# A change to a kernel

A Trainium2 kernel in raw Bass. Each change is traced through the code before it is run; then its result is given, and at the end why.

## The inputs

From the reference program:

~~~python
D_MODEL = 2048
BATCH = 1
SEQ = 256
DEPTH = 1
MIX_WIDTH = D_MODEL
RWKV_WIDTH = MIX_WIDTH // 2
RWKV_HEAD = 64
RWKV_HEADS = RWKV_WIDTH // RWKV_HEAD
DECAY_LORA = 64
AAA_LORA = 64
GATE_LORA = 160
RWKV_LN_EPS = 64e-5
ATT_WIDTH = MIX_WIDTH - RWKV_WIDTH
ATT_HEAD = 128
ATT_HEADS = ATT_WIDTH // ATT_HEAD
ATT_KV_HEADS = 2
IDX_HEADS = 16
IDX_HEAD = 64
TOPK_MAX = 256
Q_BLOCK = 128
ROPE_THETA = 500000.0
N_MEM = 256
CROSS_HEADS = 4
CROSS_HEAD = 128
D_FF = 4 * D_MODEL
NORM_EPS = 1e-5
RWKV_SPLITS = (RWKV_WIDTH, RWKV_WIDTH, RWKV_WIDTH, DECAY_LORA, AAA_LORA, GATE_LORA)
ATT_SPLITS = (ATT_WIDTH, ATT_KV_HEADS * ATT_HEAD, ATT_KV_HEADS * ATT_HEAD,
              IDX_HEADS * IDX_HEAD, IDX_HEAD, IDX_HEADS)
RWKV_COLS = sum(RWKV_SPLITS)
ATT_COLS = sum(ATT_SPLITS)
IN_COLS = RWKV_COLS + ATT_COLS
CHUNK = 64
N_META = 16
HEAD_DIM = 128
SB_HEADS = 8
FOX_HEADS = 8
SB_WIDTH = SB_HEADS * HEAD_DIM
FOX_WIDTH = FOX_HEADS * HEAD_DIM
MIX_WIDTH_2 = SB_WIDTH + FOX_WIDTH
def setup_inputs(seed=0):
    out = dict(first_inputs(seed))
    for name, value in second_inputs(seed + 1).items():
        if name != "x":
            out[name + "_2"] = value
    return out
def setup_inputs(seed=0):
    import zlib
    import numpy as np
    out = dict(_drawn_inputs(seed))
    spreads = {}
    factors = {'lnx_w': 3.428,
     'lnx_b': 3.432,
     'norm_cross': 7.908,
     'norm_mem': 5.568,
     'fox_q_gain_2': 5.643,
     'fox_k_gain_2': 6.148,
     'sb_out_gain_2': 8.11,
     'fox_out_gain_2': 13.262,
     'norm_ffn_2': 7.985}
    for name, (base, spread) in spreads.items():
        noise = np.random.default_rng([zlib.crc32(name.encode()), seed]).standard_normal(out[name].shape)
        drawn = base * np.exp(spread * noise) if base else spread * noise
        out[name] = jnp.asarray(drawn.astype(out[name].dtype))
    for name, factor in factors.items():
        out[name] = (out[name] * factor).astype(out[name].dtype)
    return out
~~~

## The kernel

This version passes the check below. Parts that the changes do not touch are left out, as marked.

~~~python
import numpy as np
import concourse.bass as bass
from concourse import mybir
from concourse.alu_op_type import AluOpType as ALU
from contextlib import ExitStack
FP32 = mybir.dt.float32
I32 = mybir.dt.int32
U32 = mybir.dt.uint32
FP32R = mybir.dt.float32r
ACT = mybir.ActivationFunctionType
AX = mybir.AxisListType.X
P = 128
D = 2048
SEQ = 256
TILES = SEQ // P
META = 16
CTX = META + SEQ
SLABS = D // P
FF = 4 * D
R_W, R_HEAD = 1024, 64
# ... lines 21 to 24 left out
I_HEADS, I_HEAD = 16, 64
IN_COLS = RWKV_COLS + A_W + 2 * A_KV * A_HEAD + I_HEADS * I_HEAD + I_HEAD + I_HEADS
# ... lines 27 to 41 left out
KI0 = QI0 + I_HEADS * I_HEAD
WI0 = KI0 + I_HEAD
# ... lines 44 to 54 left out
class Product:
    def __init__(self, name, w, k, col0, widths, tok, per_body, lo=META, hi=CTX, row0=0, packed=False, near=False):
# ... lines 57 to 60 left out
        self.tiles = k // (P * SLOT_SLABS)
# ... lines 62 to 80 left out
class Chain:
    def __init__(self, eng, sem):
        self.eng, self.sem, self.n = eng, sem, 0
    def __call__(self, ins):
        self.n += 1
        ins.then_inc(self.sem, 1)
        self.eng.wait_ge(self.sem, self.n)
        return self.n
def build(nc, A, out):
    with ExitStack() as ctx:
        sems = {}
        def sem(name):
            if name not in sems:
                sems[name] = ctx.enter_context(nc.semaphore(name))
            return sems[name]
        TOTAL = 53120
        X0 = 14816
        XN, RING = SLABS * CTX, SLOTS * SLOT_SLABS * CHUNK
        BASE = X0 + 2 * XN
# ... lines 100 to 104 left out
        for name, off, n in (("w_hi", RING, PARTS * CHUNK), ("w_lo", RING + PARTS * CHUNK, PARTS * CHUNK),
                             ("x_hi", X0, XN), ("x_lo", X0 + XN, XN),
# ... lines 107 to 109 left out
            if off > place:
                ctx.enter_context(nc.sbuf_tensor(f"space_{place}", [P, off - place], FP32))
# ... lines 112 to 115 left out
        acc = ctx.enter_context(nc.psum_tensor("acc", [P, 8, CHUNK], FP32))
        top = [0]
        def at(off, *shape):
            n = 1
            for s in shape:
                n *= s
            assert off + n <= TOTAL, (off, n)
            v = zone_all[:, off - BASE:off - BASE + n] if off >= BASE else lasting[:, off:off + n]
            assert off >= BASE or off + n <= BASE
            if len(shape) == 2:
                v = v.rearrange("p (a b) -> p a b", a=shape[0])
            if len(shape) == 3:
                v = v.rearrange("p (a b c) -> p a b c", a=shape[0], b=shape[1])
            return v
# ... lines 130 to 143 left out
        ident = take(P)
# ... lines 145 to 151 left out
        causal = take(TILES, CTX)
# ... lines 153 to 155 left out
        assert top[0] == X0
        xT = (part_at(X0, SLABS, CTX), part_at(X0 + XN, SLABS, CTX))
        top[0] += 2 * XN
        base = top[0]
        assert base == BASE
        bank = lambda k: acc[:, k, :]
# ... lines 162 to 183 left out
        Z = zone
        mem = at(Z, TILES, D)
        mem_sq = at(Z + TILES * D, TILES, D)
        memT = (part_at(Z + TILES * D, SLABS, SEQ), part_at(Z + 2 * TILES * D, SLABS, SEQ))
        xn = at(Z, TILES, D)
        z = Z
# ... lines 190 to 197 left out
        w0 = gate[:, 1]
        logd = [params[:, n] for n in range(TILES)]
        z_gate = [kk_sq, at(zs, R_W)]
        lora_up = at(zs + 6 * R_W, 3, R_W)
        loraT = at(zs + 4 * R_W, 3, SEQ)
        LORA = RWKV_COLS - XW0
        prev_rk, prev_v, prev_lora = at(Z, TILES, 2 * R_W), at(zs + 4 * R_W, TILES, R_W), at(zs + 4 * R_W, TILES, LORA)
        mu_r, mu_k, mu_v, mu_lora = at(zs - 2 * R_W, R_W), at(zs, R_W), at(zs + 6 * R_W, R_W), at(zs + 4 * R_W + TILES * LORA, LORA)
        assert zs + 9 * R_W <= TOTAL and (TILES + 1) * LORA <= R_W
        x_rest = X0 + 3 * R_W + 3 * SEQ
        state = at(x_rest, R_HEADS // 2, R_HEAD)
        lnx = at(x_rest + R_W, 2, R_W)
        n4 = 4 * P
        spots = [X0 + i * n4 for i in range(7)] + [x_rest + 3 * R_W + i * n4 for i in range(3)]
        spots += [zs + i * n4 for i in range(20 - len(spots))]
        assert max(spots) + n4 <= zs + 5 * R_W
        scr = [at(spot, n4) for spot in spots]
# ... lines 215 to 220 stand in the diff
        score = at(z, TILES, SEQ); z += TILES * SEQ
        left = at(z, SEQ); z += SEQ
        unsel = at(z, TILES, SEQ); z += TILES * SEQ
        prob = at(z, 3, 2 * CTX); z += 6 * CTX
        probT = at(z, 2, 4 * P); z += 8 * P
        assert z <= TOTAL, z
        cqT = at(Z + 2 * TILES * R_W, C_HEADS, SEQ)
        co = at(Z + 2 * TILES * R_W + C_HEADS * SEQ, TILES, C_W)
        rel = at(X0, 4, 2, SEQ)
# ... lines 230 to 235 stand in the diff
        keyI = at(z, TILES, P)
        assert max(spots) + n4 <= TOTAL - 4 * (A_HEADS + A_KV) * 16 - TILES * P
        HALF = FF // P // 2
        hidT = (part_at(base, HALF, SEQ), part_at(base + HALF * SEQ, HALF, SEQ))
        z = base + 18144
        hmeta_xn = at(z, D); z += D
        hmeta = at(z, D); z += D
        z = base + 22528
        relu_now, square_now = at(z, 4 * SEQ), at(z + 4 * SEQ, 4 * SEQ); z += 8 * SEQ
        final_gain = at(base + 24624, D)
        head_gains = small[:, 389:391]
        fbias = small[:, 391:392]
        eps_col = small[:, 392:393]
        nmax = small[:, 367:373].rearrange("p (b j) -> p b j", j=2)
        psums = small[:, 373:381].rearrange("p (b j) -> p b j", j=2)
        pinv = small[:, 381:389].rearrange("p (b j) -> p b j", j=2)
        z = base
# ... lines 253 to 274 left out
        assert z <= TOTAL, z
# ... lines 276 to 307 left out
        assert z <= TOTAL, z
        spots = [base + n * D for n in (2, 5, 7, 8)] + [n * D for n in range(4)] + [X0 + n * D for n in range(4)]
        spots += [z] + [base + n * D for n in (3, 4, 6)]
        assert z + D <= TOTAL
# ... lines 312 to 317 left out
        half_slice = lambda hx: slice(hx % 2 * HALF_ROWS, (hx % 2 + 1) * HALF_ROWS)
# ... lines 319 to 348 left out
        tile_full = [sem(f"tile_full{i}") for i in range(SLOTS)]
        hi_ready, lo_ready = sem("hi_ready"), sem("lo_ready")
        slab_used = sem("slab_used")
        acc_free = [sem(f"acc_free{i}") for i in range(8)]
# ... lines 353 to 369 left out
        s_ss, s_var, s_sd, s_rstd, s_xn = (sem(n) for n in (
            "squares_summed", "variance_ready", "deviation_ready", "scale_ready", "normed_ready"))
        s_xd = sem("normed_second_ready")
        s_tr, s_xh, s_xT = sem("transposed"), sem("x_hi_ready"), sem("xT_ready")
        s_const, s_vec, s_act, s_pool = sem("const_ready"), sem("vector_step"), sem("scalar_step"), sem("pool_step")
        s_gain, s_x, s_mem = sem("gain_rows_loaded"), sem("x_loaded"), sem("mem_loaded")
        s_rows0, s_gt, s_gains, s_pos = sem("gain_rows_cleared"), sem("gains_turned"), sem("gains_ready"), sem("positions_loaded")
# ... lines 377 to 385 left out
        g_pe, g_ve, g_ac = sem("group_products"), sem("group_vector"), sem("group_scalar")
# ... lines 387 to 407 left out
        decay_sum = lambda t: acc[:, 4 + 2 * t:6 + 2 * t].rearrange("p a b -> p (a b)")
# ... lines 409 to 415 left out
        s_shift_v, s_shift_lora = sem("shifted_v_loaded"), sem("shifted_lora_loaded")
        s_shift, s_mixed, s_par, s_lora = sem("shifted_loaded"), sem("mixed"), sem("params_loaded"), sem("lora_loaded")
        s_tanh, s_sig, s_lt, s_lT = sem("tanh_done"), sem("gate_sigmoid"), sem("lora_turned"), sem("loraT_ready")
        s_zd, s_ad, s_gd, s_cd = sem("z_done"), sem("a_done"), sem("g_done"), sem("c_done")
        s_zv, s_av, s_ze, s_ae, s_ld, s_kss, s_ksd = (sem(n) for n in (
            "z_biased", "a_biased", "z_sigmoid", "a_sigmoid", "logd_ready", "kk_summed", "kk_root"))
        s_cp, s_ea, s_en, s_kd, s_ep, s_el, s_gate = (sem(n) for n in (
            "c_before", "exp_before", "exp_minus", "key_scaled", "exp_plus", "elementwise", "gate_copied"))
        s_yr0, s_lnx, s_yv, s_ysd, s_yr, s_out = (sem(n) for n in (
            "y_rooted", "lnx_loaded", "y_var", "y_sd", "y_rwkv", "out_written"))
        a_S, a_sm, a_pr, a_T, a_PT, a_O, a_done = (sem(n) for n in (
            "scores_done", "max_ready", "prob_ready", "prob_turned", "probT_ready", "output_done", "output_read"))
        M_DSA, M_CROSS, M_FOX, M_SB = 0, 8, 12, 28
        two_of = lambda m: (m >= M_SB, (m - M_FOX) % 16 // HEADS2, (m - M_FOX) % HEADS2)
        two_nk = lambda m: META + (two_of(m)[1] + 1) * P
        two_bank = lambda m: bank(4 + m % 3)
        two_z = lambda m: two_bank(m)[:, 0:two_nk(m)]
        two_out = lambda m: two_bank(m)[:, 3 * P:4 * P]
        def places(first, second, n, ahead):
            a, b = G[first], G[second]
            if n < 2 * a.slabs + ahead:
                return first, divmod(n, a.slabs)
            return second, divmod(n - 2 * a.slabs, b.slabs)
        def hooks(first, second, calls, ahead=0):
            found = {first: {}, second: {}}
            for n, f in sorted(calls, key=lambda e: e[0]):
                name, key = places(first, second, n, ahead)
                before = found[name].get(key)
                found[name][key] = f if before is None else (lambda f=f, before=before: (before(), f()))
# ... lines 445 to 450 stand in the diff
            "meta_loaded", "const2_ready", "values_turned", "values_read", "logits_done", "logits_biased", "logits_log",
            "cum_ready", "cum_turned", "cum_column"))
        s_lw = sem("logit_weights_split")
        s_fs, s_fp, s_fr, s_fn, s_l, s_fg, s_mg, s_erow = (sem(n) for n in (
            "fox_squares", "fox_sums", "fox_roots", "fox_normed", "stick_log", "gate2_exp", "merged_ready", "expert_rows_loaded"))
        s_sk, s_skT, s_sp, s_sc, s_bs, s_be, s_ix0, s_dot, s_gelu, s_coef, s_hb = (sem(n) for n in (
            "subkeys_turned", "subkeysT_ready", "key_scores_done", "key_scores_read", "best_shifted", "best_exp",
            "experts_ready", "dots_ready", "gelu_done", "coef_ready", "hb_ready"))
        s_diag, s_coefs = sem("diagonals_ready"), sem("coefs_ready")
        rows_full = [sem(f"rows_full{n}") for n in range(PAIRS_OF_ROWS)]
        rows_used = [sem(f"rows_used{n}") for n in range(PAIRS_OF_ROWS)]
        s_hm, s_hid, s_fin, s_fgain = sem("meta_rows_loaded"), sem("hidden_ready"), sem("final_norm"), sem("final_gain_loaded")
        block = ctx.enter_context(nc.Block())
        @block.sync
        def _(sp):
            def load_params():
                chunk_done(sp, G["cross_v"], 0)
# ... lines 468 to 497 left out
            for t in range(TILES):
                for c in range(4):
                    cols = slice(c * CHUNK, (c + 1) * CHUNK)
# ... lines 501 to 504 left out
        def _(pool):
# ... lines 506 to 528 left out
            step(pool.memset(ident, 0.0))
            keep(ident, [[-1, P]], 0, 1, ALU.not_equal, 1.0)
# ... lines 531 to 542 left out
            for m, off in ((causal, 0), (strict, -1)):
                step(pool.memset(m, 0.0))
                for t in range(TILES):
                    keep(m[:, t, META:CTX], [[-1, SEQ]], t * P + off, 1, fill=NEG)
# ... lines 547 to 550 left out
            for m, full in ((tric, tri), (identc, ident)):
                for c in range(2):
                    rows = slice(c * R_HEAD, (c + 1) * R_HEAD)
# ... lines 554 to 567 left out
            for t in range(TILES):
                for col, heads_n, width, half, stride in ((Q0, A_HEADS + A_KV, A_HEAD, 16, 1), (QI0, I_HEADS + 1, I_HEAD, 8, 2)):
                    x = p[:, t, col:col + heads_n * width].rearrange("p (h d) -> p h d", h=heads_n)
                    x1, x2 = x[:, :, 0:half], x[:, :, half:2 * half]
                    sn, cs = (sincos[:, k, t, 0:16:stride].unsqueeze(1).to_broadcast([P, heads_n, half]) for k in range(2))
                    r = [rot[:, k, 0:heads_n * half].rearrange("p (h d) -> p h d", h=heads_n) for k in range(4)]
# ... lines 574 to 579 left out
                step(pool.tensor_scalar(p[:, t, WI0:WI0 + I_HEADS], p[:, t, WI0:WI0 + I_HEADS], (I_HEADS * I_HEAD) ** -0.5, None, ALU.mult))
                pool.tensor_copy(keyI[:, t].rearrange("p (a d) -> p a d", a=2),
                                 p[:, t, KI0:KI0 + I_HEAD].unsqueeze(1).to_broadcast([P, 2, I_HEAD])).then_inc(s_rope, 1)
# ... lines 583 to 588 left out
            bc = lambda x: x.unsqueeze(2).to_broadcast([P, R_HEADS, R_HEAD])
# ... lines 590 to 644 left out
        def _(act):
# ... lines 646 to 690 left out
            def quick_norm(name, g, xn, gain, junk, src=lambda t: h[:, t], twice=False):
# ... lines 692 to 702 left out
                def scale(k):
                    cols = slice(k * CHUNK, (k + 1) * CHUNK)
                    act.activation(xn[:, 0, cols], src(0)[:, cols], ACT.Copy, scale=var[:, col:col + 1]).then_inc(s_xn, 1)
                def round_group(k, t):
# ... lines 707 to 709 left out
                    for j in range(4):
                        last = act.activation(xT[0][:, 4 * k + j, META + t * P:META + (t + 1) * P], src_[:, j], ACT.Copy,
# ... lines 712 to 722 left out
            def round_turned(name, dst, gain, rows=P, tiles=TILES, slabs=SLABS, off=META, some=None, slab0=0, quarter=None):
                for t in some or range(tiles):
                    for k in range(slabs // 4) if quarter is None else (quarter,):
# ... lines 726 to 728 left out
                        cols = slice(off + t * P, off + t * P + rows)
# ... lines 730 to 816 left out
            def read_gates(t):
                act.wait_ge(s_gd, t + 1)
                act.activation(gate[:, t], acc[:, 4 + 2 * t:6 + 2 * t].rearrange("p a b -> p (a b)"), ACT.Copy).then_inc(s_gate, 1)
# ... lines 820 to 837 left out
            for n, (t, q) in enumerate(PAIRS):
# ... lines 839 to 843 left out
                for u in range(2):
                    cols = slice((q + u) * 256, (q + u) * 256 + 256)
# ... lines 846 to 857 left out
                    copy(S_(u, 8), bank(4 * u + 1)).then_inc(g_ac, 1)
                for u in range(2):
                    g_wait(act, n, "w_turned", u, 0)
                    copy(gW(u), pairs2(bank(4 * u)[:, 0:256])).then_inc(g_ac, 1)
            act.wait_ge(s_kturn, 1)
            act.activation(kiT, bank(0)[:, 0:SEQ], ACT.Copy)
            act.activation(kT, bank(1).rearrange("p (k s) -> p k s", k=A_KV), ACT.Copy).then_inc(s_kT2, 1)
            for t in range(TILES):
                act.wait_ge(s_qturn, t + 1)
                act.activation(qiT[:, t], acc[:, 2:4].rearrange("p a (j c) -> p (a j) c", c=P), ACT.Copy)
                act.activation(qT[:, t], acc[:, 4:6].rearrange("p a (j c) -> p (a j) c", c=P), ACT.Copy,
                               scale=A_HEAD ** -0.5).then_inc(s_qT2, 1)
                nk = (t + 1) * P
                for i in range(I_HEADS // 2):
                    m = t * (I_HEADS // 2) + i
                    if m == 14:
                        act.wait_ge(s_yv, TILES)
                        act.activation(yst[:, 1], yst[:, 1], ACT.Sqrt).then_inc(s_yr0, 1)
# ... lines 876 to 882 stand in the diff
                    if pre and m < m0 + n:
                        pre(m)
                    if m0 <= m - 1 < m0 + n:
                        act.wait_ge(a_sm, m)
                        if m - 1 >= 4:
                            act.wait_ge(a_done, m - 4)
                        if m - 1 >= 3:
                            act.wait_ge(a_T, m - 3)
                        exps(m - 1)
                    if m0 <= m - 2:
                        act.wait_ge(a_T, m - 1)
                        if m - 2 >= 2:
                            act.wait_ge(a_O, m - 3)
                        blocks(m - 2)
            def exps_of(src, nk):
                def go(m):
                    for j in range(2):
                        last = act.activation(prob[:, m % 3, j * nk(m):(j + 1) * nk(m)], src(m, j), ACT.Exp,
# ... lines 901 to 920 left out
            sc = lambda m, j: bank(m % 3)[:, j * SEQ:(j + 1) * SEQ]
            attend(M_CROSS, 4, exps_of(sc, lambda m: SEQ), blocks_of(lambda m: 2))
# ... lines 923 to 926 left out
            act.dma_start(hmeta[0:META], A["meta_tokens_2"]).then_inc(s_hm, 16)
            meta_norm = ("meta", lambda t: hmeta[0:META], META, hmeta_xn.unsqueeze(1))
# ... lines 929 to 932 left out
            round_and_read(G["down1"], between={
                (0, 6): lambda: norm_start(*meta_norm), (0, 14): lambda: norm_finish(*meta_norm),
                (1, 12): lambda: round_turned("meta", xT[0], 4, META, 1, off=0)})
# ... lines 936 to 955 left out
            def read_values(v, v_meta, n, n0, b):
                rows = P if n < TILES else META
                dst = v[:, n] if n < TILES else v_meta[0:META]
                act.wait_ge(s_vt, n0 + n + 1)
                act.activation(dst, acc[0:rows, b:b + 2].rearrange("p a c -> p (a c)"), ACT.Copy).then_inc(s_vr, 1)
            def read_half_values(e):
                n, half = e // 2, e % 2
                rows, cols = (P if n < TILES else META), slice(half * CHUNK, (half + 1) * CHUNK)
                act.wait_ge(s_vt, 4 + e)
                act.activation(sv[:, n, cols] if n < TILES else sv_meta[0:META, cols], bank(7)[0:rows], ACT.Copy).then_inc(s_vr, 1)
# ... lines 966 to 1004 left out
            def two_blocks(m):
                n = two_nk(m) - META
                act.wait_ge(a_T, m + 1)
                act.wait_ge(a_O, m - 1)
                act.activation(probT2[0:META, m % 2, 0:P], two_bank(m)[0:META, 0:P], ACT.Copy)
# ... lines 1010 to 1049 left out
            for e, at_ in enumerate((64, 65, 66)):
                calls.append((at_, lambda e=e: round_turned("sb", xT[0], 5, slabs=8, some=(e // 2,), quarter=e % 2)))
# ... lines 1052 to 1064 left out
            def read_scores(c):
                act.wait_ge(s_sp, c + 1)
                b = 4 * (c % 2)
                act.activation(scores[:, :, c * CHUNK:(c + 1) * CHUNK], acc[:, b:b + TILES], ACT.Copy).then_inc(s_sc, 1)
# ... lines 1069 to 1076 left out
            for hx in range(2 * TILES):
# ... lines 1078 to 1081 left out
                for i in range(ROUNDS):
                    for n in BY_PE:
                        if i:
                            act.wait_ge(rows_used[n], sums_round(hx, i))
                        for k in range(2):
                            slot = row_of(hx, i, n, k)
                            last = act.activation(diag[:, n // 2, k], ident, ACT.Copy, scale=coef[:, hx // 2, slot:slot + 1])
# ... lines 1089 to 1092 left out
        def _(dve):
            step = Chain(dve, s_vec)
            TT, TS, STT, RED = dve.tensor_tensor, dve.tensor_scalar, dve.scalar_tensor_tensor, dve.tensor_reduce
# ... lines 1096 to 1108 left out
            def rest_turned(name, dst, gain, rows=P, tiles=TILES, slabs=SLABS, off=META, slab0=0):
                for t in range(tiles):
                    for k in range(slabs // 4):
# ... lines 1112 to 1114 left out
                        cols = slice(off + t * P, off + t * P + rows)
# ... lines 1116 to 1118 left out
                        else:
                            for j in range(4):
                                last = STT(lo[:, j], src[:, j], gains[:, gain, slab0 + 4 * k + j:slab0 + 4 * k + j + 1],
# ... lines 1122 to 1131 left out
            def whole_turns(x, off):
# ... lines 1133 to 1135 left out
                step(STT(rot2, turns_f, -TWO_PI_HI, x, ALU.mult, ALU.add))
                step(STT(rot2, turns_f, -TWO_PI_LO, rot2, ALU.mult, ALU.add))
# ... lines 1138 to 1143 left out
            step(TT(ang, posf.unsqueeze(2).to_broadcast([P, TILES, 16]), invf.unsqueeze(1).to_broadcast([P, TILES, 16]), ALU.mult))
# ... lines 1145 to 1177 left out
            for t in range(TILES):
                step(TT(heads(key_t[:, t]), heads(key_t[:, t]), kss[:, t].unsqueeze(2).to_broadcast([P, R_HEADS, R_HEAD]), ALU.mult))
# ... lines 1180 to 1182 left out
            step(dve.tensor_copy(loraT[:, 0:2], acc[:, 4:6, 0:SEQ]))
# ... lines 1184 to 1194 left out
            for t in range(TILES):
# ... lines 1196 to 1199 left out
                step(STT(tmp, a_, -1.0, params[:, 2], ALU.add, ALU.mult))
                step(STT(k_, tmp, 1.0, k_, ALU.add, ALU.mult))
# ... lines 1202 to 1206 left out
                STT(kk, kk, -1.0, tmp, ALU.mult, ALU.mult).then_inc(s_kd, 1)
# ... lines 1208 to 1214 left out
            m4 = lambda m: m.unsqueeze(1).unsqueeze(1).to_broadcast([P, 2, 2, R_HEAD])
            def pair_of(u, m):
                return acc[:, 4 * u:4 * u + 2, m * P:(m + 1) * P].rearrange("p e (h c) -> p e h c", h=2)
            for n, (t, q) in enumerate(PAIRS):
# ... lines 1219 to 1229 left out
                for u in range(2):
                    g_wait(dve, n, "square", u, 0)
                    TT(four(gRK(u)), acc[:, 4 * u + 2:4 * u + 4, 0:P].rearrange("p e (h c) -> p e h c", h=2), m4(tric),
# ... lines 1233 to 1245 left out
                for c in range(2):
                    rows = slice(64 * c, 64 * c + 64)
                    for u in range(2):
                        g_wait(dve, n, f"sa{c}", u, 0)
                        TT(four(gSA(u))[rows], acc[rows, 4 * u + 2:4 * u + 4, 0:P].rearrange("p e (h c) -> p e h c", h=2),
                           four(gRight(u)[rows, 1]), ALU.add).then_inc(g_ve, 1)
                    for u in range(2):
                        g_wait(dve, n, f"state{c}", u, 0)
                        gs = slice(2 * (q + u), 2 * (q + u) + 2)
                        st = state[:, gs]
                        step(TT(st, st, pairs2(bank(4 * u)[:, 256:384]), ALU.add))
                        TT(st, st, decayC[:, t, gs, c:c + 1].to_broadcast([P, 2, R_HEAD]), ALU.mult).then_inc(g_ve, 1)
                for u in range(2):
                    g_wait(dve, n, "y", u, 0)
                    cols = slice((q + u) * 256, (q + u) * 256 + 256)
                    y = key_t[:, t, cols].rearrange("p (h e c) -> p e h c", h=2, e=2)
                    step(dve.tensor_copy(key_t[:, t, cols], bank(4 * u + 1)[:, 0:256]))
                    TT(y, acc[:, 4 * u + 2:4 * u + 4, 256:384].rearrange("p e (h c) -> p e h c", h=2), y,
                       ALU.add).then_inc(g_ve, 1)
# ... lines 1265 to 1281 stand in the diff
                src = sc
                for r in range(TOPK // 8):
                    step(dve.max(m8, src))
                    step(dve.match_replace(left[:, 0:nk], m8, src, TAKEN))
                    src = left[:, 0:nk]
                un = unsel[:, t, 0:nk]
                step(TS(un, left[:, 0:nk], TAKEN / 2, NEG, ALU.is_gt, ALU.mult))
                step(TT(un, un, causal[:, t, META:META + nk], ALU.add))
            def attend(m0, n, prepare, finish):
                for m in range(m0, m0 + n + 3):
                    if m < m0 + n:
                        dve.wait_ge(a_S, m + 1)
                        if m >= 3:
                            dve.wait_ge(a_T, m - 2)
                            dve.wait_ge(a_pr, m - 2)
                        prepare(m)
                    if m0 <= m - 3:
                        dve.wait_ge(a_O, m - 2)
                        finish(m - 3)
            def finish_of(dst):
                def go(m):
                    step(dve.reciprocal(pinv[:, m % 4], psums[:, m % 4]))
                    TT(dst(m), bank(5 + m % 2)[:, 0:2 * P].rearrange("p (j d) -> p j d", j=2),
                       pinv[:, m % 4].unsqueeze(2).to_broadcast([P, 2, P]), ALU.mult).then_inc(a_done, 1)
                return go
            def dsa_prepare(m):
                t = (m - M_DSA) // 4
                nk = (t + 1) * P
                pr = prob[:, m % 3, 0:2 * nk].rearrange("p (j s) -> p j s", j=2)
                step(TT(pr, bank(m % 3)[:, 0:2 * nk].rearrange("p (j s) -> p j s", j=2),
                        unsel[:, t, 0:nk].unsqueeze(1).to_broadcast([P, 2, nk]), ALU.add))
# ... lines 1313 to 1364 left out
            def quick_norm(name, eps, xn, gain, twice=False):
# ... lines 1366 to 1368 left out
                if twice:
                    TS(var[:, 0:2], ssum[:, 0:2], 1.0 / D, 1e-5, ALU.mult, ALU.add)
                    step(TS(var[:, 2:4], ssum[:, 2:4], 1.0 / D, None, ALU.mult))
                    STT(var[:, 2:4], var[:, 0:2], eps, var[:, 2:4], ALU.mult, ALU.add).then_inc(s_var, 1)
# ... lines 1373 to 1377 left out
                for k in range(4):
                    cols = slice(k * CHUNK, (k + 1) * CHUNK)
                    TS(xn[:, 1, cols], h[:, 1, cols], var[:, col + 1:col + 2], None, ALU.mult).then_inc(s_xd, 1)
                for k in range(4):
                    for t in range(TILES):
# ... lines 1383 to 1385 left out
                        hi, lo = (x[:, 4 * k:4 * k + 4, META + t * P:META + (t + 1) * P] for x in xT)
                        for j in range(4):
                            last = STT(lo[:, j], src[:, j], gains[:, gain, 4 * k + j:4 * k + j + 1],
# ... lines 1389 to 1404 left out
            for half in range(2):
                g = G[f"up{half}"]
# ... lines 1407 to 1422 left out
                if half == 0:
                    add_to_h(G["down0"])
            norm_scale("meta", 1e-6, META)
            add_and_sum(G["down1"], square_now[:, 0:CHUNK], {0: lambda: rest_turned("meta", xT, 4, META, 1, off=0)}, final_gain)
# ... lines 1427 to 1440 left out
            def fox_norm(i):
# ... lines 1442 to 1445 left out
                STT(x, x, head_gains[:, is_k:is_k + 1], root, ALU.mult, ALU.mult).then_inc(s_fn, 1)
            dve.wait_ge(s_lf1, 1)
            lf = logf[0:HEADS2]
            step(STT(lf[:, 2], lf[:, 0], 0.0, lf[:, 1], ALU.min, ALU.subtract))
# ... lines 1450 to 1455 left out
            for c in range(2):
                for k in (2 * c, 2 * c + 1):
                    dve.wait_ge(acc_free[k], G["fox_q"].used0[k] + 2)
                cols = slice(c * 4 * SEQ, (c + 1) * 4 * SEQ)
# ... lines 1460 to 1462 left out
            def two_prepare(m):
                sb, t, hd = two_of(m)
                z, nk = two_z(m), two_nk(m)
# ... lines 1466 to 1468 left out
                if not sb:
                    pr = prob2[:, m % 3, 0:nk]
                    step(STT(pr, z, cumf[:, t, hd:hd + 1], causal[:, t, 0:nk], ALU.add, ALU.add))
                    RED(nmax[:, m % 3, 0:1], pr, AX, ALU.max, negate=True).then_inc(a_sm, 1)
                    return
                a, b, c = (stick[:, m % 3, k, 0:nk] for k in range(3))
                dve.wait_ge(s_l, m - M_SB + 1)
                step(STT(b, z, 0.0, a, ALU.max, ALU.add))
                step(dve.tensor_tensor_scan(c[:, ::-1], b[:, ::-1], seen[:, t, 0:nk][:, ::-1], 0.0, ALU.add, ALU.mult))
                step(TT(b, z, c, ALU.subtract))
                TT(b, b, strict[:, t, 0:nk], ALU.add).then_inc(a_sm, 1)
# ... lines 1480 to 1496 left out
            def gate_heads(c):
                cols = slice(c * CHUNK, (c + 1) * CHUNK)
                for t in range(TILES):
# ... lines 1500 to 1502 left out
                    STT(heads_, heads_, var[:, t:t + 1], fgate[:, t, cols], ALU.mult, ALU.mult).then_inc(s_mg, 1)
            def rest_fox(c):
                for t in range(TILES):
# ... lines 1506 to 1508 left out
                    for j in range(4):
                        last = STT(lo[:, j], src[:, j], gains[:, 5, 8 + 4 * c + j:8 + 4 * c + j + 1],
# ... lines 1511 to 1559 left out
            def choose(t, c):
                hs, ks, js = slice(2 * c, 2 * c + 2), slice(4 * c, 4 * c + 4), slice(2 * c * E_TOP, 2 * (c + 1) * E_TOP)
# ... lines 1562 to 1567 left out
                step(TT(cand, pair[:, hs, 0].unsqueeze(3).to_broadcast(shape), pair[:, hs, 1].unsqueeze(2).to_broadcast(shape), ALU.add))
# ... lines 1569 to 1571 left out
                ins = TT(cw(t)[:, hs], best2[:, t, hs], best2[:, t, hs, 0:1].to_broadcast([P, 2, E_TOP]), ALU.subtract)
# ... lines 1573 to 1578 left out
                for q_ in range(2):
                    at_ = picked[:, 1 + q_, js].rearrange("p (h k) -> p h k", h=2).unsqueeze(3).to_broadcast(shape)
                    step(TT(cand, at_, iota16.unsqueeze(1).unsqueeze(1).to_broadcast(shape), ALU.is_equal))
                    step(TT(cand, cand, lists[:, hs, q_].unsqueeze(2).to_broadcast(shape), ALU.mult))
                    step(RED(picked[:, 1 + q_, js], rows, AX, ALU.add))
                STT(experts[:, t, js], picked[:, 1, js], float(N_KEYS), picked[:, 2, js], ALU.mult, ALU.add).then_inc(s_ix0, 1)
# ... lines 1585 to 1597 left out
            def gates(hx):
                t, hs = hx // 2, slice(4 * (hx % 2), 4 * (hx % 2) + 4)
# ... lines 1600 to 1602 left out
                step(TT(cw(t)[:, hs], cw(t)[:, hs], esum[:, t, hs].unsqueeze(2).to_broadcast([P, 4, E_TOP]), ALU.mult))
# ... lines 1604 to 1610 left out
            def weigh_rows(hx, i):
                t = hx // 2
                for n in BY_DVE:
                    dve.wait_ge(rows_full[n], (sums_round(hx, i) + 1) * 32)
                    for k in range(2):
                        slot = row_of(hx, i, n, k)
                        last = STT(h[:, t], rows_buf[2 * n + k], coef[:, t, slot:slot + 1], h[:, t], ALU.mult, ALU.add)
# ... lines 1618 to 1643 left out
        def _(pe):
# ... lines 1645 to 1683 left out
            def turn(name, is_norm, block_of, rows=P, tiles=TILES, slabs=SLABS, some=None):
                for t in some or range(tiles):
# ... lines 1686 to 1691 left out
                    for k in range(slabs // 4):
                        if group >= 4:
                            pe.wait_ge(s_xT, group - 3)
                        for j in range(4):
                            last = pe.transpose(bank(4 + group % 4)[:, j * rows:(j + 1) * rows],
                                                block_of(t, 4 * k + j), ident[0:rows, 0:rows])
                        last.then_inc(s_tr, 1)
                        group += 1
            def quick_turn(name, g, xn):
                def turn_group(k):
                    for t in range(TILES):
# ... lines 1703 to 1708 left out
                        for j in range(4):
                            s_ = 4 * k + j
                            last = pe.transpose(bank(4 + group % 4)[:, j * P:(j + 1) * P], xn[:, t, s_ * P:(s_ + 1) * P], ident)
# ... lines 1712 to 1724 left out
            pe.transpose(bank(0)[:, 0:P], gain_rows, ident).then_inc(s_gt, 1)
# ... lines 1726 to 1734 left out
            def turn_lora():
                for t in range(TILES):
                    pe.wait_ge(s_tanh, t + 1)
                    pe.transpose(bank(4)[:, t * P:(t + 1) * P], p[:, t, XW0:XW0 + P], ident)
                    pe.wait_ge(s_sig, t + 1)
                    pe.transpose(bank(5)[:, t * P:(t + 1) * P], p[:, t, XG0:XG0 + P], ident)
                    last = pe.transpose(bank(6)[0:LORA_G - P, t * P:(t + 1) * P], p[:, t, XG0 + P:XG0 + LORA_G], ident)
                last.then_inc(s_lt, 1)
            tok = lambda t: slice(t * P, (t + 1) * P)
# ... lines 1744 to 1758 left out
            def lora_g():
                for t in range(TILES):
                    pe.wait_ge(s_av, t + 1)
                    for c in range(2):
                        cols = slice(c * CHUNK, (c + 1) * CHUNK)
# ... lines 1764 to 1782 left out
            chunks = [slice(64 * c, 64 * c + 64) for c in range(2)]
            for n, (t, q) in enumerate(PAIRS):
# ... lines 1785 to 1809 left out
                for u in range(2):
# ... lines 1811 to 1813 left out
                    for b, src in enumerate((key_t, beta_t, p[:, :, R_W:2 * R_W], p[:, :, 0:R_W])):
                        for hp in range(2):
                            first = (q + u) * 256 + hp * P
                            last = pe.transpose(bank(4 * u + 2 + b // 2)[:, (b % 2) * 256 + hp * P:(b % 2) * 256 + (hp + 1) * P],
                                                src[:, t, first:first + P], ident)
# ... lines 1819 to 1865 left out
                for u in range(2):
                    after("solve3", u)
                    for hp in range(2):
                        last = pe.transpose(bank(4 * u)[:, hp * P:(hp + 1) * P], S_(u, 7)[:, hp * P:(hp + 1) * P], ident)
# ... lines 1870 to 1891 left out
                            new = bank(4 * u)[chunks[e], 256 + hp * 64:256 + (hp + 1) * 64]
                            mm(new, B_(u, j)[rows], gSA(u)[rows, j], start=True, stop=False, check=True)
                            last = mm(new, K(u, j)[rows], V(u, j)[rows], start=False, stop=True, check=True)
                        last.then_inc(g_pe, 1)
                for u in range(2):
                    for j in range(4):
                        last = by_chunk(4 * u + 1, j, gRB(u), gSA(u)[:, j], start=False, stop=j == 3, check=True)
                    last.then_inc(g_pe, 1)
            for u in range(2):
                g_wait(pe, len(PAIRS) - 1, "state1", u, 1)
                g_wait(pe, len(PAIRS) - 1, "y", u, 1)
            pe.wait_ge(s_rope, TILES)
            for t in range(TILES):
                pe.transpose(bank(0)[:, t * P:(t + 1) * P], keyI[:, t], ident)
                for k in range(A_KV):
                    last = pe.transpose(bank(1)[:, k * SEQ + t * P:k * SEQ + (t + 1) * P],
                                        p[:, t, K0 + k * P:K0 + (k + 1) * P], ident)
            last.then_inc(s_kturn, 1)
            for t in range(TILES):
                if t:
                    pe.wait_ge(s_qT2, t)
                for k, col in ((2, QI0), (4, Q0)):
                    for i in range(8):
                        last = pe.transpose(bank(k + i // 4)[:, (i % 4) * P:(i % 4 + 1) * P],
                                            p[:, t, col + i * P:col + (i + 1) * P], ident)
                last.then_inc(s_qturn, 1)
# ... lines 1918 to 1932 stand in the diff
                        if m >= 3:
                            pe.wait_ge(a_pr, m - 2)
                        scores_of(m).then_inc(a_S, 1)
                    if m0 <= m - 2 < m0 + n:
                        k = m - 2
                        pe.wait_ge(a_pr, k + 1)
                        if k >= 2:
                            pe.wait_ge(a_PT, k - 1)
                        slot = 0
                        for j in range(heads_n):
                            for off, size in blocks(k):
                                last = pe.transpose(bank(3 + k % 2)[0:size, slot * P:(slot + 1) * P],
                                                    pr_of(k, j)[:, off:off + size], ident)
                                slot += 1
                        last.then_inc(a_T, 1)
                    if m0 <= m - 3:
                        k = m - 3
                        pe.wait_ge(a_PT, k + 1)
                        if k >= 2:
                            pe.wait_ge(a_done, k - 1)
                        nb = len(blocks(k))
                        for j in range(heads_n):
                            for n_, (off, size) in enumerate(blocks(k)):
                                slot = j * nb + n_
                                last = pe.matmul(bank(5 + k % 2)[:, j * P:(j + 1) * P],
                                                 pT_of(k)[0:size, slot * P:(slot + 1) * P], values(k, j, n_),
                                                 start=n_ == 0, stop=n_ == nb - 1)
                        last.then_inc(a_O, 1)
            def dsa_scores(m):
                t, i = (m - M_DSA) // 4, (m - M_DSA) % 4
                nk = (t + 1) * P
                for j in range(2):
                    hd = 2 * i + j
                    last = pe.matmul(bank(m % 3)[:, j * nk:(j + 1) * nk], qT[:, t, hd], kT[:, hd // (A_HEADS // A_KV), 0:nk],
                                     start=True, stop=True)
                return last
            def dsa_values(m, j, n_):
# ... lines 1970 to 1976 stand in the diff
            pe.wait_ge(s_yr, TILES)
            turn("mixed", False, lambda t, s: key_t[:, t, s * P:(s + 1) * P] if s < R_W // P else
                 p[:, t, Q0 + (s - R_W // P) * P:Q0 + (s - R_W // P + 1) * P])
            pe.wait_ge(s_xT, g0["mixed"] + 8)
            product(G["mix"], xT)
            product(G["cross_q"], xT, at_first=quick_turn("cross", G["cross_q"], xn))
            for k in range(4):
                pe.wait_ge(acc_free[k], G["cross_o"].used0[k] + 1)
            def cross_scores(m):
                t, i = (m - M_CROSS) // 2, (m - M_CROSS) % 2
                for j in range(2):
                    last = pe.matmul(bank(m % 3)[:, j * SEQ:(j + 1) * SEQ], cqT[:, 2 * i + j, t * P:(t + 1) * P],
                                     ckT[:, 2 * i + j], start=True, stop=True)
                return last
            attend(M_CROSS, 4, 2, cross_scores, lambda m: [(0, P), (P, P)],
                   lambda m, j, n_: cv[:, n_, (2 * ((m - M_CROSS) % 2) + j) * P:(2 * ((m - M_CROSS) % 2) + j + 1) * P],
                   lambda m, j: prob[:, m % 3, j * SEQ:(j + 1) * SEQ], lambda m: probT[:, m % 2])
            pe.wait_ge(a_done, M_CROSS + 4)
# ... lines 1995 to 1997 left out
            for half in range(2):
                product(G[f"up{half}"], xT, at_first=quick_turn("mlp", G["up0"], xn) if half == 0 else {})
                chunks_in = (half + 1) * (FF // CHUNK // 2)
                pe.wait_ge(s_hid, chunks_in - 2)
                down_hooks = {(0, HALF - 8): lambda n=chunks_in: pe.wait_ge(s_hid, n - 1), (0, HALF - 4): lambda n=chunks_in: pe.wait_ge(s_hid, n)}
                if half:
                    down_hooks[1, 4] = lambda: turn("meta", True, lambda t, s: hmeta_xn[0:META, s * P:(s + 1) * P], META, 1)
                product(G[f"down{half}"], hidT, down_hooks)
            first_hooks = quick_turn("mix2", G["fox_kv"], xn2)
            def turn_values(n, b):
                for hd in range(HEADS2):
                    src = vT[:, hd, META + n * P:META + (n + 1) * P] if n < TILES else vT[:, hd, 0:META]
                    last = pe.transpose(bank(b + hd // 4)[0:src.shape[-1], (hd % 4) * P:(hd % 4 + 1) * P], src, ident)
# ... lines 2011 to 2039 left out
            def turn_cum():
                pe.wait_ge(s_lf2, 1)
                pe.wait_ge(s_fr, 2)
                for t in range(TILES):
                    last = pe.transpose(bank(4)[:, t * HEADS2:(t + 1) * HEADS2], logf[0:HEADS2, 0, META + t * P:META + (t + 1) * P],
                                        ident[0:HEADS2, 0:HEADS2])
# ... lines 2046 to 2053 left out
            def two_scores(m):
                sb, t, hd = two_of(m)
                nk, tok = two_nk(m), slice(t * P, (t + 1) * P)
                pe.wait_ge(a_done, m - 2)
                if sb:
                    pe.matmul(two_z(m), sqT[:, hd, tok], skT[:, hd, 0:nk], start=True, stop=True).then_inc(a_S, 1)
                    return
                pe.matmul(two_z(m), fqT[:, hd, tok], fkT[:, hd, 0:nk], start=True, stop=False)
                pe.matmul(two_z(m), pick[0:HEADS2, hd], logf[0:HEADS2, 1, 0:nk], start=False, stop=True).then_inc(a_S, 1)
            two_parts = lambda m: [(0, META)] + [(META + b * P, P) for b in range(two_of(m)[1] + 1)]
            def two_turn(m):
                pe.wait_ge(a_pr, m + 1)
                pe.wait_ge(a_sm, m + 1)
                for n, (off, size) in enumerate(two_parts(m)):
                    last = pe.transpose(two_bank(m)[0:size, n * P:(n + 1) * P], prob2[:, m % 3, off:off + size], ident)
                last.then_inc(a_T, 1)
            def two_values(m):
                sb, t, hd = two_of(m)
                cols = slice(hd * P, (hd + 1) * P)
                pe.wait_ge(a_PT, m + 1)
                for n, (off, size) in enumerate(two_parts(m)):
                    v = (sv_meta if sb else fv_meta)[0:META, cols] if n == 0 else (sv if sb else fv)[:, n - 1, cols]
# ... lines 2076 to 2092 left out
            def turn_half_values(e):
                n, half = e // 2, e % 2
# ... lines 2095 to 2099 left out
                for j in range(4):
                    hd = 4 * half + j
                    src = vT[:, hd, META + n * P:META + (n + 1) * P] if n < TILES else vT[:, hd, 0:META]
                    last = pe.transpose(bank(7)[0:src.shape[-1], j * P:(j + 1) * P], src, ident)
                last.then_inc(s_vt, 1)
            def turn_fox(c, t):
# ... lines 2106 to 2112 left out
                for j in range(4):
                    first = W2 + (4 * c + j) * P
                    last = pe.transpose(fox_bank(c, t)[:, j * P:(j + 1) * P], merged[:, t, first:first + P], ident)
# ... lines 2116 to 2118 left out
            def turn_sb(t, k):
# ... lines 2120 to 2123 left out
                for j in range(4):
                    last = pe.transpose(bank(4 + group % 4)[:, j * P:(j + 1) * P], merged[:, t, (4 * k + j) * P:(4 * k + j + 1) * P], ident)
# ... lines 2126 to 2138 left out
            def turn_subkeys():
                pe.wait_ge(s_erow, 32)
                for k in range(4):
                    for j in range(4):
                        last = pe.transpose(bank(4 + k)[:, j * P:(j + 1) * P], subk[:, 4 * k + j], ident)
# ... lines 2144 to 2189 left out
~~~

## The check

Each version is built for the chip and then run in the instruction-level simulator with its race detector on. The run must end, and the outputs must be finite and agree with the reference within bounds. A version can fail by a data race, a semaphore race, a deadlock, NaN or inf, wrong values, a read of memory that it has not written, or a refusal by the build. The simulator fills memory that was never written with NaN and refuses most reads of bytes that still belong to an earlier tile.

## Change 1, to the kernel above

~~~diff
--- before.py
+++ after.py
@@ -215,6 +215,7 @@
         lower16c, lower_restc, upperc, upper16c = (m[:, 0:R_HEAD] for m in (lower16, lower_rest, upper, upper16))
         tric, identc = upper[:, R_HEAD:P], upper16[:, R_HEAD:P]
         assert X0 + 7 * n4 <= x_rest and spots[9] + n4 <= X0 + 2 * XN
+        head_diag = [at(Z + TILES * R_W, I_HEADS, P)]
         z = Z + 3 * TILES * R_W
         qiT = at(z, TILES, I_HEADS // 2, P); z += SEQ * I_HEADS // 2
         qT = at(z, TILES, A_HEADS, P); z += SEQ * A_HEADS
@@ -230,6 +231,8 @@
         kiT = at(x_rest + R_W - 3 * SEQ, SEQ)
         assert X0 + 8 * SEQ * 2 <= x_rest + R_W - 3 * SEQ
         kT = at(x_rest + R_W - 2 * SEQ, A_KV, SEQ)
+        head_diag.append(at(X0 + 8 * SEQ, I_HEADS, P))
+        assert X0 + 8 * SEQ + I_HEADS * P <= x_rest + R_W - 3 * SEQ
         y_sq = at(x_rest + 3 * R_W, R_W)
         z = TOTAL - 4 * (A_HEADS + A_KV) * 16 - TILES * P
         rot = at(z, 4, (A_HEADS + A_KV) * 16); z += 4 * (A_HEADS + A_KV) * 16
@@ -445,6 +448,8 @@
             return found[first], found[second]
         step_at = lambda k: 3 * k + 1
         s_ang, s_trig, s_rope, s_kturn, s_kT2 = (sem(n) for n in ("angle_ready", "sines_ready", "rotated", "keys_turned", "keyT_ready"))
+        s_hdiag = sem("head_diagonals_ready")
+        ix_bank, sum_bank = (lambda m: bank(6 * (m % 2))), (lambda t: bank(1 + 6 * t))
         s_qturn, s_qT2, s_ix, s_rel, s_acc2, s_sel = (sem(n) for n in (
             "queries_turned", "queryT_ready", "index_product", "relu_ready", "index_added", "selected"))
         s_meta, s_c2, s_vt, s_vr, s_lg, s_lf0, s_lf1, s_lf2, s_ct, s_cc = (sem(n) for n in (
@@ -876,7 +881,7 @@
                     act.wait_ge(s_ix, m + 1)
                     if m >= 4:
                         act.wait_ge(s_acc2, m - 3)
-                    act.activation(rel[:, m % 4, :, 0:nk], acc[:, 6 * (m % 2):6 * (m % 2) + 2, 0:nk],
+                    act.activation(rel[:, m % 4, :, 0:nk], ix_bank(m)[:, 0:2 * nk].rearrange("p (j s) -> p j s", j=2),
                                    ACT.Relu).then_inc(s_rel, 1)
             def attend(m0, n, exps, blocks, pre=None):
                 for m in range(m0, m0 + n + 2):
@@ -1265,17 +1270,14 @@
             for t in range(TILES):
                 nk = (t + 1) * P
                 sc = score[:, t, 0:nk]
-                step(dve.tensor_copy(sc, causal[:, t, META:META + nk]))
-                for i in range(I_HEADS // 2):
-                    m = t * (I_HEADS // 2) + i
-                    dve.wait_ge(s_rel, m + 1)
-                    for j in range(2):
-                        last = STT(sc, rel[:, m % 4, j, 0:nk], p[:, t, WI0 + 2 * i + j:WI0 + 2 * i + j + 1], sc,
-                                   ALU.mult, ALU.add)
-                        if j == 0:
-                            step(last)
-                    last.then_inc(s_acc2, 1)
-                    dve.wait_ge(s_acc2, m + 1)
+                if t == 0:
+                    for n in range(TILES):
+                        dve.wait_ge(s_rope, n + 1)
+                        TT(head_diag[n], ident.unsqueeze(1).to_broadcast([P, I_HEADS, P]),
+                           p[:, n, WI0:WI0 + I_HEADS].unsqueeze(2).to_broadcast([P, I_HEADS, P]), ALU.mult).then_inc(s_hdiag, 1)
+                dve.wait_ge(s_acc2, (t + 1) * I_HEADS // 2)
+                TT(sc, sum_bank(t)[:, 0:nk], causal[:, t, META:META + nk], ALU.add).then_inc(s_sel, 1)
+                dve.wait_ge(s_sel, t + 1)
                 if t == TILES - 1:
                     dve.wait_ge(s_yr0, 1)
                     dve.reciprocal(yst[:, 1], yst[:, 1]).then_inc(s_ysd, 1)
@@ -1918,15 +1920,24 @@
                 pe.wait_ge(s_kT2, 1)
                 pe.wait_ge(s_qT2, t + 1)
                 nk = (t + 1) * P
-                for i in range(I_HEADS // 2):
+                for i in range(I_HEADS // 2 + 2):
                     m = t * (I_HEADS // 2) + i
-                    if m >= 2:
+                    if i < I_HEADS // 2:
+                        if m >= 2:
+                            pe.wait_ge(s_rel, m - 1)
+                        for j in range(2):
+                            half = slice(j * I_HEAD, (j + 1) * I_HEAD)
+                            last = pe.matmul(ix_bank(m)[:, j * nk:(j + 1) * nk], qiT[half, t, i], kiT[half, 0:nk],
+                                             start=True, stop=True)
+                        last.then_inc(s_ix, 1)
+                    if i >= 2:
                         pe.wait_ge(s_rel, m - 1)
-                    for j in range(2):
-                        half = slice(j * I_HEAD, (j + 1) * I_HEAD)
-                        last = pe.matmul(bank(6 * (m % 2) + j)[:, 0:nk], qiT[half, t, i], kiT[half, 0:nk],
-                                         start=True, stop=True)
-                    last.then_inc(s_ix, 1)
+                        if i == 2:
+                            pe.wait_ge(s_hdiag, t + 1)
+                        for j in range(2):
+                            last = pe.matmul(sum_bank(t)[:, 0:nk], head_diag[t][:, 2 * (i - 2) + j], rel[:, (m - 2) % 4, j, 0:nk],
+                                             start=i == 2 and j == 0, stop=i == I_HEADS // 2 + 1 and j == 1)
+                        last.then_inc(s_acc2, 1)
             def attend(m0, n, heads_n, scores_of, blocks, values, pr_of, pT_of):
                 for m in range(m0, m0 + n + 3):
                     if m < m0 + n:
@@ -1970,7 +1981,7 @@
                 kv = (2 * ((m - M_DSA) % 4) + j) // (A_HEADS // A_KV)
                 return p[:, n_, V0 + kv * P:V0 + (kv + 1) * P]
             nk1 = lambda m: ((m - M_DSA) // 4 + 1) * P
-            pe.wait_ge(s_rel, I_HEADS)
+            pe.wait_ge(s_sel, TILES)
             attend(M_DSA, 8, 2, dsa_scores, lambda m: [(b * P, P) for b in range((m - M_DSA) // 4 + 1)], dsa_values,
                    lambda m, j: prob[:, m % 3, j * nk1(m):(j + 1) * nk1(m)], lambda m: probT[:, m % 2])
             pe.wait_ge(a_done, M_DSA + 8)
~~~

### Trace

1. Hunks in order.
 - `head_diag[0]` at `Z + TILES * R_W`: 16×128 = 2048 words.
 - `head_diag[1]` at `X0 + 8 * SEQ`: 2048 words, with an assert.
 - New semaphore `s_hdiag`; `ix_bank` gives bank 0 or 6, `sum_bank` gives bank 1 or 7.
 - ScalarE relu now reads both heads from one bank.
 - VectorE's 16-step score accumulation is replaced by two diagonal builds, a wait on `s_acc2`, and one add of `causal` incrementing `s_sel`.
 - PE puts both index products of `m` in one bank, and adds the diagonal sum products, incrementing `s_acc2`.
 - PE waits on `s_sel` instead of `s_rel` before `attend`.

2. Space of `head_diag[1]`. X0 = 14816 and `rel` takes 4·2·256 = 2048 words, up to 16864. `head_diag[1]` runs 16864 to 18912. `x_rest` = 14816 + 3072 + 768 = 18656, and `kiT` starts at 18656 + 1024 − 768 = 18912. The assert holds with equality and there is no overlap with `rel` or `kiT`. It does cover the scratch spots of X0 up to 18400 and the first 256 words of `state` (18656 to 19168).

3. Are those bytes still in use when VectorE writes the diagonals? VectorE has just run `g_wait(dve, n, "y", u, 0)` for both u of the last pair. PE issues the y products after its other products of the pair, and matmuls complete in program order by the TensorE page, so PE's scratch and state reads are over. VectorE's own last state writes precede the `step(dve.tensor_copy(...))` of the y block, which waits on its completion on the same strict FIFO engine. No printed line shows a later reader of that scratch.

4. `head_diag[0]` at Z+2048 to Z+4096. The lines that place `beta_t` and `gate` are left out, so the earlier occupant cannot be named. It lies below `qiT` at Z+6144, so the new query tensors are clear of it. The point stays open.

5. Who writes the operands of the diagonals? `ident` is a constant long made. `p[:, n, WI0:...]` is scaled in Pool's `step(pool.tensor_scalar(...))`, and the following `tensor_copy` increments `s_rope`. VectorE waits `s_rope` at n+1 = 1, then 2. Both inputs are broadcast to [128,16,128]. The result is diag[q,h,c] = ident[q,c]·w[q,h]. In the matmul the contraction over q leaves w[q]·rel[q,s], the wanted term.

6. Sum loop by hand.
 - t=0, i=0 and 1: index products 0 and 1 only.
 - i=2: product 2 waits `s_rel` ≥ 1, then the sum waits `s_rel` ≥ 1 and `s_hdiag` ≥ 1 and uses slot 0, `start=True`.
 - i=9: m=9, sum of m=7, wait `s_rel` ≥ 8, `stop=True` at j=1. `s_acc2` becomes 8.
 - t=1, i=0: m=8 waits `s_rel` ≥ 7. At i=2, m=10, the sum takes rel slot 0 after `s_rel` ≥ 9 and `s_hdiag` ≥ 2. At i=9, m=17, `s_rel` ≥ 16, `s_acc2` = 16.

 Relu m waits `s_acc2` ≥ m−3, so slot m%4 has been read by the sum of m−4. For m=8 that is 5, already supplied by t=0. No cycle arises: PE at m needs relu m−2, which needs sum m−6. At m=14 ScalarE also waits `s_yv`; the line that raises it is left out, and the change does not touch that wait.

7. Sum banks. Bank 1 held the turned keys, and PE waits `s_kT2` before the loop. Bank 7 was free once y and state1 were waited for. Each sum bank has a single accumulation group, so `first_mm` of the index products, which clears bits only in bank 0 or 6, does no harm. VectorE reads bank 1 at `s_acc2` ≥ 8 while PE moves to banks 2 to 5 and then 0, 6 and 7. `attend` rewrites bank 1 only after `s_sel` ≥ 2. That closes this hand-over.

8. The index bank. Before: `bank(6 * (m % 2) + j)`, a separate bank per j. After: `pe.matmul(ix_bank(m)[:, j * nk:(j + 1) * nk], qiT[half, t, i], kiT[half, 0:nk], ...)`. With j=0 the operands start at partition 0 with K=64; with j=1 at partition 64 with K=64. These are two different row tiles of the array, (0,0) and (64,0). The output is partitions 0 to 127 for both, so all four quadrants of bank 0, columns 0:128 and 128:256 at t=0, 0:256 and 256:512 at t=1. Size fits: 512 words is a whole bank.

 Question: is anything between them? No wait stands between j=0 and j=1; only the second increments `s_ix`. Program order alone would have to do. The Trainium skill's PSUM page says that different row tiles may not access one PSUM bank at the same time, that software must order them, and that two such writes into one bank and quadrant raise a collision at four or more fp32 columns, disjoint columns being no help. The tensor engine page says matmuls in distinct row groups run concurrently, a few nanoseconds apart. So m=0 at t=0 already has two overlapping writers in bank 0, and each of the 16 values of m repeats it. In-order completion does not stop the overlap.

9. Does the unchanged code put different row tiles in one bank and quadrant? The group code reads `acc[:, 4*u+2:4*u+4, ...]` as "p e (h c)", with e across banks. The printed `new` products write partitions `chunks[e]`, but their row tile goes by `rows`, which a left-out line sets. What is printed gives no case of the new pattern, and the old index code kept one bank per half.

10. Remaining places. The relu read `ix_bank(m)[:, 0:2*nk]` is viewed as [P,2,nk] and matches the writes. The final `TT` has one PSUM input and one SBUF input, which is legal. `score` is then waited for through `s_sel` ≥ t+1 before `dve.max`. Adding `causal` last rather than first leaves the scores as they were, but summing the heads on PE can change rounding of the scores; a flip at the top-k edge is possible but slight. The old waits of VectorE on `s_rel` go with its `rel` reads, and PE now holds them.

11. Weighing. Step 8 is met at m=0, on every schedule, and nothing printed orders the two writes. The unseen occupant in step 4 ranks below it. The values themselves would be right if the collision went unnoticed, which is the main way a pass could come. The forecast is a PSUM bank conflict between the two row-tile products of one index step.

Verdict before the run: it fails with a data race (chance of passing: 30 in 100).

### Result

The version failed with a data race.

~~~text
PsumBankConflict: PSUM bank conflict (core 0): PE WRITE(acc) and the earlier PE WRITE(acc) both use PSUM bank 0, partitions 0-31, and nothing orders them: the earlier instruction is PE instruction #3250 and engine PE is only synchronized with PE instructions through #3249. PSUM collision: two Tensor Engine matmuls from different row tiles (stationary operands at SBUF partitions 0 and 64, tiling mode 64x128) write the same PSUM bank quadrant (partitions 0-127 and 0-127) without ordering. The PE array runs different row tiles of one tiling mode concurrently; on trn2 this is NRT error 1004 (PSUM_COLLISION) at 4 or more fp32 columns per matmul and silently wrong sums at 1-2 columns.
Prior Instruction I-17467 :  PE Matmult wait:S[queryT_ready]>=1 out=[dt.float32@acc_set:[[4096, 128], [1, 128]]] in=[dt.float32@lasting_set+18912:[[23520, 64], [1, 128]], dt.float32@zone_set+20192:[[29600, 64], [1, 128]]] start_tensor_calc=True stop_tensor_calc=True tile_size=(64, 128) tile_position=(0, 0) 
Current Instruction I-17468 :  PE Matmult out=[dt.float32@acc_set+128:[[4096, 128], [1, 128]]] in=[dt.float32@lasting_set+1524192:[[23520, 64], [1, 128]], dt.float32@zone_set+1914592:[[29600, 64], [1, 128]]] start_tensor_calc=True stop_tensor_calc=True tile_size=(64, 128) tile_position=(64, 0)  update:S[index_product]++1
~~~

## Trying a fix

Step 8 found it. I-17467 and I-17468 are its j=0 and j=1 products of m=0: tile positions (0, 0) and (64, 0), acc columns 0 and 128 of bank 0. PE instruction #3250 is unfinished when the second starts; a wait on completion must separate them.

~~~diff
--- before.py
+++ after.py
@@ -879,5 +879,5 @@
                         act.wait_ge(s_yv, TILES)
                         act.activation(yst[:, 1], yst[:, 1], ACT.Sqrt).then_inc(s_yr0, 1)
-                    act.wait_ge(s_ix, m + 1)
+                    act.wait_ge(s_ix, 2 * m + 2)
                     if m >= 4:
                         act.wait_ge(s_acc2, m - 3)
@@ -1928,7 +1928,8 @@
                         for j in range(2):
                             half = slice(j * I_HEAD, (j + 1) * I_HEAD)
-                            last = pe.matmul(ix_bank(m)[:, j * nk:(j + 1) * nk], qiT[half, t, i], kiT[half, 0:nk],
-                                             start=True, stop=True)
-                        last.then_inc(s_ix, 1)
+                            pe.matmul(ix_bank(m)[:, j * nk:(j + 1) * nk], qiT[half, t, i], kiT[half, 0:nk],
+                                      start=True, stop=True).then_inc(s_ix, 1)
+                            if j == 0:
+                                pe.wait_ge(s_ix, 2 * m + 1)
                     if i >= 2:
                         pe.wait_ge(s_rel, m - 1)
~~~

Each half now raises `s_ix`, and PE waits for 2m+1 before the second, so one row tile finishes before the other writes the bank. ScalarE waits for 2m+2, both halves; the next use of that bank already waits for the relu. The last count is 32. A left-out user of `s_ix` would be a new risk. The unseen occupants under `head_diag`, left open by step 4, could still hide a second fault. Chance of passing: 80 in 100.

The patched version passed the check.

The run confirms that ordering the halves clears the bank conflict and that no second fault shows in the simulator; the patched version was not run on a chip. The cause's "is unfinished when the second starts" says too much: the message says "nothing orders them". The patch cures the fault. It keeps the one-bank layout and the diagonal sums, and gives up the overlap of the two halves. No other printed place needs mending.

## Why change 1 failed

The rule stands in the message and on the Trainium skill's PSUM page: row tiles of one tiling mode must not write one bank and quadrant unordered. At four or more fp32 columns per matmul, and there are 128 here, the page and the message give error 1004, so a chip is expected to report the collision too. Before the change, `bank(6 * (m % 2) + j)` gave each half its own bank.

The trace in hindsight. Step 8 decided it: the right instructions, bank, partitions and columns. One attribution is stretched: "disjoint columns being no help" is measured on the page for pairs of different engines; for two row tiles the page names only bank and quadrant, and the message, with its offset of 128, settles it here for the checker.

Step 4 (occupant of `head_diag[0]`), step 6 (who raises `s_yv`) and step 9 (`rows` of the `new` products) rested on left-out lines. The patched version keeps both diagonals, both sum banks and the waits on `s_yv` and `s_acc2` as they were, and leaves the `new` products alone, so the simulator found no fault at any of these places. It also accepts the new sum of the scores, doubted in step 10.

To carry over. When two matmuls whose operands start at different partitions (here 0 and 64) are merged into one PSUM bank, check whether they are different row tiles of one tiling mode writing the same quadrants; neither issue order on PE nor, by this message, separate columns keeps them apart. A wait on the first product's completion does, as in the patch, and so does a bank for each, as before the change.
